# A change to a kernel

A Trainium2 kernel in raw Bass. Each change is traced through the code before it is run; then its result is given, and at the end why.

## The inputs

From the reference program:

~~~python
D_MODEL = 2048
BATCH = 1
SEQ = 256
DEPTH = 1
DEC_BATCH = 8
DEC_SEQ = 1
PAST_LEN = 2048
PAGE_SIZE = 128
S5_WIDTH = D_MODEL // 2
S5_GROUP = 16
S5_GROUPS = S5_WIDTH // S5_GROUP
S5_STATE = 64
HG_WIDTH = D_MODEL // 2
HG_HEAD_DIM = 128
HG_HEADS = HG_WIDTH // HG_HEAD_DIM
HG_CHUNK = 64
SPLIT_SIZES = (S5_WIDTH, HG_WIDTH, HG_WIDTH, HG_WIDTH, HG_WIDTH, D_MODEL, D_MODEL)
IN_COLS = sum(SPLIT_SIZES)
SPLIT_POINTS = tuple(np.cumsum(SPLIT_SIZES)[:-1].tolist())
N_GROUPS = 4
EXPERTS_PER_GROUP = 8
N_EXPERTS = N_GROUPS * EXPERTS_PER_GROUP
TOP_K = 2
D_EXPERT = 256
PLE_DIM = 256
DEEPNORM_ALPHA = (2 * DEPTH) ** 0.25
DEEPNORM_BETA = (8 * DEPTH) ** -0.25
LN_EPS = 1e-5
RMS_EPS = 1e-6
DT_MIN = 1e-3
DT_MAX = 1e-1
kernel_name = "s5_hgrn2_gated_parallel_hiermoe_decoder_step"
F32 = jnp.float32
~~~

The reference program's inputs, by name, type and shape:

~~~text
x_prompt: float32 [1, 256, 2048]
x_sample: float32 [8, 1, 2048]
p_prompt: float32 [1, 1, 256, 256]
p_sample: float32 [1, 8, 1, 256]
state_s5_re: float32 [1, 8, 64, 64]
state_s5_im: float32 [1, 8, 64, 64]
state_hgrn: float32 [1, 8, 8, 128, 128]
w_in: float32 [1, 2048, 9216]
s5_lambda_re: float32 [1, 64, 64]
s5_lambda_im: float32 [1, 64, 64]
s5_log_dt: float32 [1, 64]
s5_b_re: float32 [1, 64, 64, 16]
s5_b_im: float32 [1, 64, 64, 16]
s5_c_re: float32 [1, 64, 16, 64]
s5_c_im: float32 [1, 64, 16, 64]
s5_d: float32 [1, 1024]
s5_w_glu: float32 [1, 1024, 1024]
hg_lower_bounds: float32 [1, 1024]
hg_norm_gain: float32 [1, 128]
w_branch_a: float32 [1, 1024, 2048]
w_branch_b: float32 [1, 1024, 2048]
w_out: float32 [1, 2048, 2048]
ln1_gain: float32 [1, 2048]
ln1_bias: float32 [1, 2048]
w_group_router: float32 [1, 2048, 4]
b_group_router: float32 [1, 4]
w_expert_router: float32 [1, 2048, 32]
b_expert_router: float32 [1, 32]
w_exp_gate: float32 [1, 32, 2048, 256]
w_exp_up: float32 [1, 32, 2048, 256]
w_exp_down: float32 [1, 32, 256, 2048]
w_ple_proj: float32 [1, 256, 2048]
w_ple_gate: float32 [1, 2048, 2048]
ln2_gain: float32 [1, 2048]
ln2_bias: float32 [1, 2048]
~~~

## The kernel

This version passes the check below. Parts that the changes do not touch are left out, as marked.

~~~python
from contextlib import ExitStack
import numpy as np
import concourse.bass as bass
from concourse import mybir
F32 = mybir.dt.float32
F32R = mybir.dt.float32r
I32 = mybir.dt.int32
U32 = mybir.dt.uint32
ALU = mybir.AluOpType
ACT = mybir.ActivationFunctionType
AX_X = mybir.AxisListType.X
P = 128
D = 2048
KD = D // P
# ... lines 15 to 19 left out
KW = W // P
# ... lines 21 to 31 left out
PLANS = [[[0, 1, 2, 3], [4, 5, 6, 7]] + QUADS[:2] + PAIRS[4:6] + QUADS[2:]] + [PAIRS] * 4
# ... lines 33 to 42 left out
C_ID, C_LT, C_IO, C_MJ, C_MC, C_MB, C_CS = 0, 128, 256, 384, 388, 390, 392
# ... lines 44 to 46 left out
def shape_constants():
    r = np.arange(128)
    c = np.zeros((128, C_END), np.float32)
    c[:, C_ID:C_ID + 128] = np.eye(128)
# ... lines 51 to 64 left out
RD = 4
RH = 2
# ... lines 67 to 73 left out
def build(nc, t, outs):
    base = (nc.sbuf_base + 63) // 64 * 64
    end = nc.sbuf_usable_end
    R_CONST = base
    R_XT = R_CONST + 17920
# ... lines 79 to 81 left out
    R_RAW = R_GAB + 2 * KD * NT * 4
    R_HI = R_RAW + RD * 8192
    R_AR = R_HI + RH * 8192
    assert R_AR + 59520 <= end
    used_const = [R_CONST]
    def at(name, off, shape, dt=F32):
        return nc.alloc_sbuf_tensor_at(name, shape, dt, offset=off)
    def const(name, shape, dt=F32):
# ... lines 90 to 92 left out
        off = used_const[0]
        used_const[0] = off + (size + 31) // 32 * 32
        assert used_const[0] <= R_XT, name
        return at(name, off, shape, dt)
    ident = const("ident", [P, 128])
# ... lines 98 to 103 left out
    rowsel_at = used_const[0]
    rowsel = const("rowsel", [HG, HG, 128])
    masks_at = used_const[0]
    masks = const("masks", [P, 8, 128])
    dskip = const("dskip", [P, KW])
    gnorm = const("gnorm", [P, 1])
    lbraw = const("lbraw", [P, KW])
    lb = const("lb", [P, KW])
# ... lines 112 to 117 stand in the diff
    ab = const("ab", [P, 2, NST])
    mag = const("mag", [P, NST])
    stats = const("stats", [P, 3, 4, 6])
    mv = const("mv", [P, 3, 2])
    rstd = const("rstd", [P, 3])
    nmr = const("nmr", [P, 3])
    XT = at("XT", R_XT, [P, KD, NT])
    U = at("U", R_Z, [P, KW, NT])
    Q = at("Q", R_Z + ZSZ, [P, KW, NT])
# ... lines 127 to 133 left out
    raw = at("raw", R_RAW, [P, RD, 2048])
    lo = at("lo", R_RAW, [P, RD, 2048], F32R)
    hi = at("hi", R_HI, [P, RH, 2048], F32R)
# ... lines 137 to 196 left out
    plebuf = at("plebuf", sigtmp_at, [P, 4, NT])
# ... lines 198 to 205 left out
    outh = at("outh", R_AR + 16384, [P, 2, 512], F32R)
    outl = at("outl", R_AR + 20480, [P, 2, 512], F32R)
    Xg = at("Xg", R_Z + 24576, [P, KD, 256])
    mslot = [at(f"mslot{n}", off, [P, 2048]) for n, off in enumerate(
        [R_GAB + 8192 * q for q in range(4)] + [R_RAW + 8192 * q for q in range(4)] + [R_HI, R_HI + 8192])]
    gsil = at("gsil", masks_at, [P, FE])
    hid = at("hid", masks_at + 1024, [P, FE])
# ... lines 213 to 219 stand in the diff
    lnrow = at("lnrow", R_AR + 45568, [KD, 2, 128])
    wsum = at("wsum", R_AR + 46720, [P, 2, 36])
    wall = at("wall", R_AR + 47264, [P, 2, 36])
    diag = at("diag", sigtmp_at, [P, 2, NT])
    spread_ln = at("spread_ln", R_AR + 16384, [P, 2, NT])
    small_at = [rowsel_at]
# ... lines 226 to 268 left out
    with ExitStack() as ctx:
# ... lines 270 to 272 left out
        s_const, s_id, s_vec = sem("const_loaded"), sem("identity_loaded"), sem("vectors_loaded")
        s_x = [sem("x_left_loaded"), sem("x_right_loaded")]
        s_par, s_bc = sem("s5_params_loaded"), sem("s5_bc_loaded")
        ln_ld, p_ld, r_ld, ln2_ld = sem("ln1_loaded"), sem("p_loaded"), sem("router_loaded"), sem("ln2_loaded")
        landed = [sem(f"chunk_landed{s}") for s in range(RD)]
        m_land = [sem(f"expert_chunk_landed{n}") for n in range(RM)]
        hi_done, lo_done, chunk_used = sem("high_done"), sem("low_done"), sem("chunk_used")
# ... lines 280 to 282 left out
        misc_ready = sem("side_bank_ready")
# ... lines 284 to 296 left out
        outT, st_out = sem("states_transposed"), sem("stores_done")
# ... lines 298 to 315 left out
        ple_sum, ple_sig = sem("ple_gate_summed"), sem("ple_sigmoid_done")
# ... lines 317 to 324 left out
        def chunk(n):
            def view(w, kq, cb, nk, nc_):
                return w[0, kq * nk * 128:(kq + 1) * nk * 128, cb * nc_:(cb + 1) * nc_].rearrange(
# ... lines 328 to 336 left out
            return view(t["w_out"], (n - N_O) % 4, (n - N_O) // 4, 4, 512)
        def ahead_of(n):
            return (n + 1,) if n + 1 < N_END else ()
        s5_at = {}
        for tau in range(NST):
            c = 12 + 2 * tau if tau < 10 else 32 + (tau - 10) * 4 // 5
# ... lines 343 to 352 stand in the diff
        first_block = [sum(len(b) for b in BLOCKS[:rnd]) for rnd in range(len(BLOCKS))]
        def block_of(rnd, g):
            for blk, groups in enumerate(BLOCKS[rnd]):
                if g in groups:
                    return blk, groups.index(g), g == groups[-1]
        def next_block(rnd, g):
# ... lines 359 to 361 left out
        def ple_places(cb, kqs):
            for kq in kqs:
                m_at["pg", cb, kq] = len(m_size)
# ... lines 365 to 375 left out
        for rnd, plan in enumerate(PLANS):
            for g, experts in enumerate(plan):
                for s in range(4):
# ... lines 379 to 381 left out
                    if rnd == 0 and g in PLE_AT:
                        ple_places(PLE_AT[g], PLE_SLICE.get(s, ()))
                if g:
                    down_places(rnd, g - 1)
            down_places(rnd, len(plan) - 1)
# ... lines 387 to 399 left out
        def side_read(eng, name):
            n, b, use = misc[name]
# ... lines 402 to 413 left out
        def _(pe):
            ring = [4, 5, 6, 7]
            def side(name):
# ... lines 417 to 419 left out
                misc[name] = (len(misc), b, uses[b])
# ... lines 421 to 425 left out
            def mm(out, w, x, start, stop):
                return nc.tensor.matmul(out, w, x, start=start, stop=stop)
            def mm3(out, wh, wl, xh, xl, start, stop):
                mm(out, wh, xh, start, False)
                mm(out, wh, xl, False, False)
                return mm(out, wl, xh, False, stop)
            pe.wait_ge(s_id, 16)
            for k in range(KD):
                if k % (KD // 2) == 0:
                    pe.wait_ge(s_x[k // (KD // 2)], 48)
                b = side(("x", k))
                for tt, (t0, tn) in enumerate(TOK):
# ... lines 438 to 445 stand in the diff
                        cols = slice(k * 512 + m * 128, k * 512 + (m + 1) * 128)
                        first, stop = kq == 0 and k == 0, last_kq and k == nk - 1
                        kx = kq * nk + k
                        if xh is None:
                            ins = mm(bank[m][:, 0:NT], raw[:, slot, cols], xraw[:, kx], first, stop)
                        else:
                            ins = mm3(bank[m][:, 0:NT], hi[:, hslot, cols], lo[:, slot, cols],
                                      xh[:, kx], xl[:, kx], first, stop)
                    if last_kq and m < 3:
                        ins.then_inc(acc_ready, 1)
                ins.then_inc(chunk_used, 1)
# ... lines 457 to 481 left out
            def hgrn(hg, p):
                H0 = hg * HG
                if p == 0:
                    for c in range(2):
                        b = side(("v", hg, c))
                        for hh in range(HG):
                            last = nc.tensor.transpose(b[:, hh * 128:(hh + 1) * 128],
                                                       IV[:, H0 + hh, c * 128:(c + 1) * 128], ident[:, :])
                        last.then_inc(misc_ready, 1)
                    pe.wait_ge(h_k, hg + 1)
                    for name, src, h0 in (("sv", IV, H0), ("sk", kk, 0)):
                        b = side((name, hg))
                        for hh in range(HG):
                            last = nc.tensor.transpose(b[0:NB, hh * 128:(hh + 1) * 128],
                                                       src[:, h0 + hh, T:NT], ident[:, :])
# ... lines 497 to 513 left out
                if p == 8:
                    pe.wait_ge(h_kts, hg + 1)
                    for c in range(2):
                        b = side(("k", hg, c))
                        for hh in range(HG):
                            last = nc.tensor.transpose(b[:, hh * 128:(hh + 1) * 128],
                                                       kt[:, 0, hh, c * 128:(c + 1) * 128], ident[:, :])
# ... lines 521 to 565 left out
            for c in range(N_GLU):
                if c == 1:
                    pe.wait_ge(dt_wide, 1)
                    b = side("par")
                    for i in range(3):
                        last = nc.tensor.transpose(b[:, 32 * i:32 * i + 32], parnat[:, i, :],
                                                   ident[0:32, 0:32])
                    last.then_inc(misc_ready, 1)
                if c == 5 or c == 6:
                    pe.wait_ge(blk_ready, c - 4)
                    for ri in range(2):
                        for half in range(2):
                            b = side((c, ri, half))
                            for q in range(4):
                                k = half * 4 + q
                                last = nc.tensor.transpose(
                                    b[:, q * 128:(q + 1) * 128],
                                    yblk[:, ri].rearrange("p t c -> p (t c)")[:, k * 128:(k + 1) * 128],
                                    ident[:, :])
                            last.then_inc(misc_ready, 1)
                if c == 7:
                    b = side("s")
                    for q in range(4):
                        last = nc.tensor.transpose(b[:, q * 128:(q + 1) * 128], snat[:, q // 2, q % 2, :],
                                                   ident[:, :])
# ... lines 591 to 610 left out
                for tau in s5_at.get(c, []):
# ... lines 612 to 614 left out
                if c == S5_END:
# ... lines 616 to 618 left out
                    b = side("fin")
                    for ri in range(2):
                        last = nc.tensor.transpose(b[0:NST, ri * 128:(ri + 1) * 128], fin[:, ri, :],
                                                   ident[:, :])
                    last.then_inc(misc_ready, 1)
                    b = side("xso")
                    for q in range(4):
# ... lines 626 to 633 stand in the diff
                    pe.wait_ge(lo_done, split_count(c) + 1)
# ... lines 635 to 641 stand in the diff
                    if n - n0 < parts[1]:
                        pe.wait_ge(a_lo, parts[0] + kq)
                    pe.wait_ge(lo_done, split_count(n) + 1)
                    dense_chunk(n, blk, 4, kq, kq == kqs - 1, xh, xl, None, n % RD, split_count(n) % RH)
                    if after is not None and kq == 1 and blk > blk0:
                        after(blk - blk0 - 1)
                if after is not None:
# ... lines 649 to 658 left out
            for k in range(2):
                for tt, (t0, tn) in enumerate(TOK):
                    last = nc.tensor.transpose(b2[k][:, t0:t0 + tn], ptok[0:tn, tt, k * 128:(k + 1) * 128],
                                               ident[0:tn, 0:tn])
# ... lines 663 to 665 left out
            for i in range(2):
                last = nc.tensor.transpose(b[:, i * KD:(i + 1) * KD], lnrow[:, i, :], ident[0:KD, 0:KD])
            last.then_inc(misc_ready, 1)
            def raw_logits(j):
# ... lines 670 to 674 left out
                for J in range(4 * j, 4 * j + 4):
                    last = mm(bank[7][0:36, 0:NT], wrr[:, J], XT[:, J], J == 0, J == KD - 1)
                if j == 3:
                    last.then_inc(logT_done, 1)
            def to_tokens(name, src, ready):
                def go(j):
                    pe.wait_ge(ready, j + 1)
                    for tt, (t0, tn) in enumerate(TOK):
                        b = side((name, j, tt))
                        for q in range(4):
                            last = nc.tensor.transpose(b[0:tn, q * 128:(q + 1) * 128],
                                                       src[:, 4 * j + q, t0:t0 + tn], ident[:, :])
# ... lines 687 to 689 left out
            dense(N_O, N_END, BLK_O, 4, MH, ML, to_tokens("h", XT, hpre), parts=(6, 4))
            def logits_by_token():
                b = side("log")
                pe.wait_ge(logT_read, 1)
                for tt, (t0, tn) in enumerate(TOK):
                    last = nc.tensor.transpose(b[0:tn, tt * 36:(tt + 1) * 36], logT[:, t0:t0 + tn],
                                               ident[0:36, 0:36])
# ... lines 697 to 731 left out
            def ple_gate(cb, kq):
                c = m_at["pg", cb, kq]
                m_landed(pe, c)
                if cb == 0 and kq == 0:
                    pe.wait_ge(ht_done, KD)
                for m in range(4):
                    if kq == 0:
                        banks_free(m)
                    for k in range(4):
                        last = mm(bank[m][:, 0:NT], mslot[c % RM][:, k * 512 + m * 128:k * 512 + (m + 1) * 128],
                                  HT[:, 4 * kq + k], kq == 0 and k == 0, kq == 3 and k == 3)
                    if kq == 3 and m < 3:
# ... lines 744 to 757 left out
            def ple_tokens(cb):
                pe.wait_ge(ple_mul, 4 * cb + 4)
                for tt, (t0, tn) in enumerate(TOK):
                    b = side(("ple", cb, tt))
                    for q in range(4):
                        last = nc.tensor.transpose(b[0:tn, q * 128:(q + 1) * 128], plebuf[:, q, t0:t0 + tn],
                                                   ident[:, :])
# ... lines 765 to 771 left out
            def rest(j):
                for tt, (t0, tn) in enumerate(TOK):
                    b = side(("rest", j, tt))
                    for q in range(4):
                        last = nc.tensor.transpose(b[0:tn, q * 128:(q + 1) * 128], HT[:, 4 * j + q, t0:t0 + tn],
                                                   ident[:, :])
                    last.then_inc(misc_ready, 1)
            def slots(rnd, g):
# ... lines 780 to 785 left out
                for tt, (t0, tn) in enumerate(TOK):
                    last = nc.tensor.transpose(b[:, t0:t0 + tn], sel[tt], ident[0:tn, 0:tn])
# ... lines 788 to 836 left out
            def gate_up(rnd, g, between):
# ... lines 838 to 847 left out
                for s in range(4):
                    slot = [m_at["g", rnd, g, s, i] for i in range(ne)]
# ... lines 850 to 854 left out
                    for i in range(ne):
                        m_landed(pe, slot[i])
                    for k in range(4):
                        kx = 4 * s + k
                        for i in range(ne):
                            rows = slice(width * i, width * (i + 1))
                            x = place_in_block * 128 + width * i
                            w = mslot[slot[i] % RM].rearrange("p (i k f) -> p k i f", k=4, i=2)
# ... lines 863 to 867 left out
            def down(rnd, g, after=None):
# ... lines 869 to 871 left out
                for h, (n0, n1) in enumerate(pieces(rnd, g)):
                    if after is not None and h:
                        for nb in range(*pieces(rnd, g)[h - 1]):
                            after(nb)
                    slot = [m_at["d", rnd, g, h, i] for i in range(ne)]
                    for i in range(ne):
                        m_landed(pe, slot[i])
                    for nb in range(n0, n1):
                        banks_free(nb)
                        for j in range(2):
                            for i in range(ne):
                                rows = slice(width * i, width * (i + 1))
                                at_ = (j * (n1 - n0) + nb - n0) * 512
                                last = mm(bank[nb][rows, :], hidT[:, j, rows],
                                          mslot[slot[i] % RM][:, at_:at_ + 512], j == 0, j == 1)
                                if nb == n1 - 1 and j == 1:
                                    last.then_inc(m_used, 1)
                if after is not None:
# ... lines 890 to 892 left out
            def turn(rnd, g):
                b = side(("hid", rnd, g))
                pe.wait_ge(hid_done, first_group[rnd] + g + 1)
                for j in range(2):
                    last = nc.tensor.transpose(b[:, j * 128:(j + 1) * 128], hid[:, j * 128:(j + 1) * 128],
                                               ident[:, :])
                last.then_inc(misc_ready, 1)
            def expert_round(rnd):
# ... lines 901 to 906 left out
                for g in range(groups):
                    nxt = next_block(rnd, g)
                    def between(s):
# ... lines 910 to 916 left out
                        if nxt is not None:
# ... lines 918 to 925 left out
                        if rnd == 0 and g in PLE_AT:
                            for kq in PLE_SLICE.get(s, ()):
                                ple_gate(PLE_AT[g], kq)
# ... lines 929 to 934 left out
                        ple_tokens(PLE_AT[g])
                    turn(rnd, g)
                for nb in range(4):
                    scatter(rnd, groups - 2, nb)
                down(rnd, groups - 1, lambda nb: scatter(rnd, groups - 1, nb))
            def norm_rows(again):
                pe.wait_ge(ln2_ld, 32)
                for r in range(8):
                    b = side(("row", again, r))
                    mm(b[:, :], ident[0:8, r:r + 1].to_broadcast([8, 128]), ln2row[:, :], True, True).then_inc(
                        misc_ready, 1)
            expert_round(0)
            pe.wait_ge(flag_ready, 1)
            more = pe.value_load(flag[0:1, 0:1], min_val=0, max_val=1)
            with pe.If(more > 0):
                for rnd in range(1, len(PLANS)):
                    expert_round(rnd)
                norm_rows(1)
        @block.sync
# ... lines 954 to 959 stand in the diff
                    sp.dma_start(craw[:, i], t[n][0].rearrange("(k g) c n -> (g c) k n", g=8)).then_inc(s_bc, 16)
# ... lines 961 to 971 stand in the diff
                sp.dma_start(rowsel[:, :, :], cc[0:HG, C_RS:C_RS + 512].rearrange("p (h n) -> p h n", h=HG)).then_inc(
# ... lines 973 to 995 stand in the diff
                sp.dma_start(raw[:, n % RD, :].rearrange("p (k n) -> p k n", k=c.shape[1]), c).then_inc(
                    landed[n % RD], 16)
            def slot_free(c):
                if c >= RM:
                    sp.wait_ge(m_used, c - RM + 1)
                elif c < 4:
                    sp.wait_ge(a_lo, 9)
                elif c < 8:
                    sp.wait_ge(chunk_used, N_END - RD + c - 4 + 1)
                else:
                    sp.wait_ge(chunk_used, N_END - RH + c - 8 + 1)
            def ple_load(cb, kqs):
                for kq in kqs:
                    c = m_at["pg", cb, kq]
                    slot_free(c)
                    sp.dma_start(mslot[c % RM].rearrange("p (k n) -> p k n", k=4),
                                 t["w_ple_gate"][0].rearrange("(k p) n -> p k n", p=P)[
                                     :, 4 * kq:4 * kq + 4, cb * 512:(cb + 1) * 512]).then_inc(m_land[c % RM], 16)
# ... lines 1014 to 1019 left out
            def expert_round(rnd):
                plan = PLANS[rnd]
                number = {}
                def expert(g, i):
                    e = plan[g][i]
                    return bass.ds(e if e < FIXED else number[g][i], 1)
                def gate_up_load(g, s):
                    for i in range(len(plan[g])):
# ... lines 1028 to 1034 left out
                def down_load(g):
                    for h, (n0, n1) in enumerate(pieces(rnd, g)):
                        for i in range(len(plan[g])):
# ... lines 1038 to 1043 left out
                for g in range(len(plan)):
                    if plan[g][0] >= FIXED:
                        sp.wait_ge(order_ready, 1)
                        number[g] = [sp.value_load(order[0:1, e:e + 1], min_val=0, max_val=NEXP - 1)
                                     for e in plan[g]]
                    for s in range(4):
                        gate_up_load(g, s)
                        if rnd == 0 and g in PLE_AT:
# ... lines 1052 to 1062 stand in the diff
                for tt, (t0, tn) in enumerate(TOK):
                    dst = outs[0][0, t0:t0 + tn, :] if tt < 2 else outs[1].rearrange("b a d -> (b a) d")
                    for half in range(2 if tt < 2 else 1):
                        cs = slice(1024 * half, 1024 * (half + 1)) if tt < 2 else slice(0, D)
                        sp.wait_ge(f_out, 6 * again + (2 * tt + half + 1 if tt < 2 else 6))
                        sp.dma_start(dst[:, cs], ynorm[0:tn, tt, cs]).then_inc(y_out, 16)
            store_rows(0)
# ... lines 1070 to 1079 left out
        def _(pool):
            def state_view(x, h):
                return x[0, :, h].rearrange("b k v -> k b v")
            for k in range(KD):
                side_read(pool, ("x", k))
                nc.gpsimd.tensor_tensor(XL[:, k, :], XT[:, k, :], XH[:, k, :].bitcast(F32),
# ... lines 1086 to 1099 left out
            for ri in range(2):
                pool.dma_start(outs[2 + ri].rearrange("a b (t g) n -> (a b t) (g n)", g=2),
                               finT[:, ri, :]).then_inc(st_out, 16)
            pool.wait_ge(outT, 2)
            for ri in range(2):
                pool.dma_start(outs[5 + ri][0].rearrange("(r b) (t g) n -> (b t) r (g n)", r=2, g=2),
                               xs[:, ri, :].rearrange("p (r n) -> p r n", r=2)).then_inc(st_out, 16)
# ... lines 1107 to 1109 left out
            for h in range(HEADS):
# ... lines 1111 to 1113 left out
                if h + 2 < HEADS:
                    pool.wait_ge(misc_ready, misc[("o", hg, hh)][0] + 1)
                    pool.wait_ge(h_sto[h % 2], 16 * (h // 2 + 1))
                    pool.dma_start(stS[:, h % 2], state_view(t["state_hgrn"], h + 2)).then_inc(h_stq[h % 2], 16)
                if hh == HG - 1:
                    pool.wait_ge(h_fin, hg + 1)
                    pool.dma_start(outs[4][0, 0, hg * HG:(hg + 1) * HG].rearrange("h k v -> k h v"),
                                   Sf[:, :, :]).then_inc(st_out, 16)
# ... lines 1122 to 1126 left out
            with nc.allow_non_contiguous_dma(reason="router columns, a feature on each partition"):
                pool.dma_start(wrr[:, :, 0:4], t["w_group_router"][0].rearrange("(k p) g -> p k g", p=P)).then_inc(
                    r_ld, 16)
                pool.dma_start(wrr[:, :, 4:36],
                               t["w_expert_router"][0].rearrange("(k p) g -> p k g", p=P)).then_inc(r_ld, 16)
            pool.dma_start(rbias[:, 0:4], t["b_group_router"].to_broadcast([P, 4])).then_inc(r_ld, 16)
            pool.dma_start(rbias[:, 4:36], t["b_expert_router"].to_broadcast([P, 32])).then_inc(r_ld, 16)
# ... lines 1134 to 1139 stand in the diff
                nc.gpsimd.memset(sels[:, buf, :].bitcast(F32), 0.0).then_inc(zeroed, 1)
            pool.wait_ge(flag_ready, 1)
            for tt in range(3):
                nc.gpsimd.memset(atok[:, tt, :], 0.0).then_inc(zeroed, 1)
            pool.wait_ge(st_out, 16 * 6)
            for i in range(2):
                pool.wait_ge(h_sto[i], 16 * 4)
        @block.scalar
        def _(act):
            def side(name):
                n, b, use = misc[name]
                act.wait_ge(misc_ready, n + 1)
                return bank[b], misc_read[b]
# ... lines 1153 to 1158 stand in the diff
                s = split_count(n)
                act.wait_ge(landed[n % RD], 16 * (n // RD + 1))
                if s >= RH:
                    prev = n - RH if n - RH >= N_GLU or n < N_GLU else 4 * SPLIT_IN - RH + (n - N_GLU)
                    act.wait_ge(chunk_used, prev + 1)
                nc.scalar.activation(hi[:, s % RH, :], raw[:, n % RD, :], ACT.Copy).then_inc(hi_done, 1)
            def hgrn(hg, p):
                if p == 0:
                    for n, name in enumerate((("v", hg, 0), ("v", hg, 1), ("sv", hg), ("sk", hg))):
                        b, read = side(name)
                        if n < 2:
                            nc.scalar.activation(vtok[:, n].rearrange("p h v -> p (h v)"), b[:, :],
                                                 ACT.Copy).then_inc(read, 1)
                        else:
                            nc.scalar.activation((svtok, sktok)[n - 2][:, :], b[0:NB, :], ACT.Copy).then_inc(
                                read, 1)
                if p == 8:
                    for c in range(2):
                        b, read = side(("k", hg, c))
                        nc.scalar.activation(ktok[:, c].rearrange("p h v -> p (h v)"), b[:, :],
                                             ACT.Copy).then_inc(read, 1)
                if p == 9:
                    b, read = side(("S", hg, 0))
                    nc.scalar.activation(S0[:, :, :].rearrange("p h v -> p (h v)"), b[:, :],
                                         ACT.Copy).then_inc(read, 1)
                if 11 <= p <= 14:
                    hh = p - 11
                    b, read = side(("o", hg, hh))
                    nc.scalar.activation(O4[:, hh, :], b[:, 0:NT], ACT.Copy)
                    nc.scalar.activation(sq[:, hh, :], b[:, 0:NT], ACT.Square).then_inc(read, 1)
# ... lines 1189 to 1195 stand in the diff
                    high(c + 1)
                if c == 1:
                    act.wait_ge(ang_ready, 1)
                    nc.scalar.activation(par[:, 5], par[:, 4], ACT.Abs).then_inc(abs_done, 1)
                    nc.scalar.activation(par[:, 3], par[:, 3], ACT.Exp).then_inc(trig_done, 1)
                    act.wait_ge(lb_diff, 1)
                    nc.scalar.activation(lbraw[:, :], lbraw[:, :], ACT.Exp).then_inc(lb_exp, 1)
# ... lines 1203 to 1206 left out
                if c == 5 or c == 6:
                    for ri in range(2):
                        for half in range(2):
                            b, read = side((c, ri, half))
                            dst = (BBT, CT)[c - 5][:, ri, half * 4:half * 4 + 4, :].rearrange("p k n -> p (k n)")
                            nc.scalar.activation(dst, b[:, :], ACT.Copy,
                                                 scale=-1.0 if c == 6 and ri else 1.0).then_inc(read, 1)
                if c == 7:
                    b, read = side("s")
                    nc.scalar.activation(sT[:, :, :].rearrange("p r n -> p (r n)"), b[:, :], ACT.Copy).then_inc(
# ... lines 1217 to 1220 left out
                for hg, p in hg_at.get(c, []):
                    hgrn(hg, p)
                if c % 4 == 3:
                    for m in range(4):
# ... lines 1225 to 1239 left out
                        nc.scalar.activation(dst, src, ACT.Copy if z in (0, 3) else ACT.Sigmoid).then_inc(
                            acc_read[m], 1)
            def bulk(xh, xraw, ready):
                act.wait_ge(*ready)
                nc.scalar.activation(xh, xraw, ACT.Copy).then_inc(a_hi, 1)
            high(N_GLU)
            act.wait_ge(h_done, 1)
            act.wait_ge(st_out, 16 * 6)
# ... lines 1248 to 1250 left out
            for n in range(N_GLU, N_END):
                for ahead in ahead_of(n):
                    high(ahead)
# ... lines 1254 to 1267 left out
                if n == N_O:
                    for k in range(2):
                        b, read = side(f"p{k}")
                        nc.scalar.activation(pT[:, k, :], b[:, 0:NT], ACT.Copy).then_inc(read, 1)
                def to_htok(j):
                    for tt, (t0, tn) in enumerate(TOK):
                        b, read = side(("h", j, tt))
                        act.wait_ge(stat_done, 3 * j + tt + 1)
                        nc.scalar.activation(by_feature(htok[0:tn, tt, :])[:, 32 * j:32 * j + 32, :],
                                             b[0:tn, :].rearrange("p (f k) -> p f k", k=KD),
                                             ACT.Copy).then_inc(read, 1)
# ... lines 1279 to 1283 left out
                if n == N_END - 1:
                    to_htok(3)
                    act.wait_ge(logT_done, 1)
                    nc.scalar.activation(logT[:, :], bank[7][0:36, 0:NT], ACT.Copy).then_inc(logT_read, 1)
# ... lines 1288 to 1300 left out
            nc.scalar.activation(hS[0:NB], by_k(htok[0:NB, 2, :]), ACT.Copy).then_inc(h_high, 1)
            for tt in range(2):
                nc.scalar.activation(hH[:, tt], by_k(htok[:, tt, :]), ACT.Copy).then_inc(h_high, 1)
            act.wait_ge(ln_ld, 64)
            def features():
                for k in range(KD):
                    if k % 8 == 0:
                        act.wait_ge(ht_mul, 2 + k // 8 * 2)
                    nc.scalar.activation(HT[:, k, :], XT[:, k, :], ACT.Identity, bias=lnk[:, 1, k:k + 1],
                                         scale=lnk[:, 0, k:k + 1]).then_inc(ht_done, 1)
            def ple_sigmoid(cb):
                if cb:
                    act.wait_ge(misc_ready, misc["ple", cb - 1, 2][0] + 1)
# ... lines 1314 to 1319 left out
            def slots(rnd, g):
                b, read = side(("st", rnd, g))
                nc.scalar.activation(SelT[:, g % 2, :], b[:, 0:NT], ACT.Copy).then_inc(read, 1)
# ... lines 1323 to 1325 left out
                for i in range(ne):
                    rows = slice(width * i, width * (i + 1))
                    last = nc.scalar.activation(combg[rows, g % 2:g % 2 + 1], b[rows, i:i + 1], ACT.Copy)
# ... lines 1329 to 1337 left out
            def store(rnd, g):
                for nb in range(4):
                    down_done(act, rnd, g, nb)
                    if nb >= 2:
                        act.wait_ge(misc_ready, misc["sc", rnd, g, nb - 2, 2][0] + 1)
                    elif first_group[rnd] + g:
                        act.wait_ge(misc_ready, misc[("sc", *group_before(rnd, g), nb + 2, 2)][0] + 1)
                    else:
                        act.wait_ge(sel_ready, 2)
                    nc.scalar.activation(outh[:, nb % 2, :], bank[nb][:, :], ACT.Copy).then_inc(out_high, 1)
# ... lines 1348 to 1350 left out
            def turn(rnd, g):
                b, read = side(("hid", rnd, g))
                nc.scalar.activation(hidT[:, :, :].rearrange("p j s -> p (j s)"), b[:, 0:256], ACT.Copy).then_inc(
                    read, 1)
            def expert_round(rnd):
# ... lines 1356 to 1360 left out
                for g in range(groups):
                    nxt = next_block(rnd, g)
                    early = 6 if nxt is not None else 0
# ... lines 1364 to 1373 left out
                    for u in range(early, 8 if nxt is not None else early):
# ... lines 1375 to 1380 left out
            def norm_rows(again):
                for r in range(8):
# ... lines 1383 to 1385 left out
                    nc.scalar.activation(ln2[:, r // 4, (r % 4) * 512:(r % 4 + 1) * 512], b[:, :],
                                         ACT.Copy).then_inc(read, 1)
# ... lines 1388 to 1401 left out
        def _(dve):
# ... lines 1403 to 1410 left out
            def side(name):
                n, b, use = misc[name]
                dve.wait_ge(misc_ready, n + 1)
                return bank[b], misc_read[b]
            def low(n):
                s = split_count(n)
                dve.wait_ge(hi_done, s + 1)
                v.tensor_tensor(lo[:, n % RD, :], raw[:, n % RD, :], hi[:, s % RH, :].bitcast(F32),
                                ALU.subtract).then_inc(lo_done, 1)
            v.memset(ones[:, :], 1.0).then_inc(s_ones, 1)
            for k in range(KD):
# ... lines 1422 to 1427 stand in the diff
                settle()
                link(v.tensor_tensor(oml[:, :], oml[:, :], lbraw[:, :], ALU.mult))
                settle()
                link(v.tensor_tensor(lb[:, :], oml[:, :], oml[:, :], ALU.subtract))
                settle()
                link(v.tensor_scalar(oml[:, :], lb[:, :], -1.0, 1.0, ALU.mult, ALU.add))
# ... lines 1434 to 1503 left out
            def last_powers(i):
                w = LEVELS[-1]
                if i == 0:
                    dve.wait_ge(tab_done, 4 * (len(LEVELS) - 1))
                cr = Pr[:, :, w - 1:w].to_broadcast([P, NST, w])
                ci = Pi[:, :, w - 1:w].to_broadcast([P, NST, w])
                dst, x, y, op = ((Pr, cr, ci, ALU.subtract), (Pi, ci, cr, ALU.add))[i]
                new = dst[:, :, w:2 * w]
                link(v.tensor_tensor(ptmp[:, :, :], Pr[:, :, 0:w], x, ALU.mult))
                link(v.tensor_tensor(new, Pi[:, :, 0:w], y, ALU.mult))
                settle()
                link(v.tensor_tensor(new, ptmp[:, :, :], new, op))
                settle()
# ... lines 1517 to 1579 left out
            def s5_y(k):
                if k == 0:
                    dve.wait_ge(s_vec, 48)
                b, read = side(("y", k))
                v.scalar_tensor_tensor(out=U[:, k, :], in0=U[:, k, :], scalar=dskip[:, k:k + 1],
# ... lines 1585 to 1642 left out
            def spread(hg, hh):
                side_read(dve, ("sv", hg))
                v.tensor_tensor(svblk[:, :, :],
                                svtok[:, hh * 128:(hh + 1) * 128].unsqueeze(1).to_broadcast([NB, NB, 128]),
                                ident[0:NB, 0:NB].unsqueeze(2).to_broadcast([NB, NB, 128]),
                                ALU.mult).then_inc(h_blk, 1)
            def hgrn(hg, p):
                H0 = hg * HG
                if p == 0:
# ... lines 1652 to 1663 left out
                    if hg:
                        dve.wait_ge(st_out, 16 * 5)
# ... lines 1666 to 1722 left out
                if p == 15:
                    for hh in range(HG):
                        b, read = side(("rb", hg, hh))
                        h = H0 + hh
                        v.scalar_tensor_tensor(out=O4[:, hh, :], in0=O4[:, hh, :], scalar=gnorm[:, 0:1],
                                               in1=b[:, 0:NT], op0=ALU.mult, op1=ALU.mult).then_inc(read, 1)
                        side_read(dve, ("rb", hg, hh))
                        link(v.tensor_tensor(G[:, h, :], G[:, h, :], O4[:, hh, :], ALU.mult))
# ... lines 1731 to 1737 stand in the diff
                if c == 0:
                    dve.wait_ge(dt_exp, 1)
                    v.tensor_copy(parnat[:, 2, :].rearrange("t (g n) -> t g n", g=2),
                                  dtn[:, :].unsqueeze(2).to_broadcast([NST, 2, 64])).then_inc(dt_wide, 1)
                if c == 1:
                    params_1()
                    dve.wait_ge(s_vec, 48)
                    v.tensor_tensor(lbraw[:, :], lbraw[:, :], lbraw[:, :], ALU.subtract).then_inc(lb_diff, 1)
                if c == 2:
                    params_2()
                if c == 3:
                    dve.wait_ge(s_const, 16 * 5)
                    input_matrix()
                if c == 5:
                    output_matrix()
                if c == 8:
# ... lines 1754 to 1761 stand in the diff
                        s5_y(tau // 4 - 1)
                if c == S5_END:
                    s5_y(KW - 1)
                    b, read = side("fin")
                    v.tensor_copy(finT[:, :, :].rearrange("p r n -> p (r n)"), b[0:NST, 0:256]).then_inc(read, 1)
                    side_read(dve, "fin")
                    v.memset(told, 0.0).then_inc(outT, 1)
# ... lines 1769 to 1772 left out
                for hg, p in hg_at.get(c, []):
                    hgrn(hg, p)
# ... lines 1775 to 1782 left out
            low(N_GLU)
# ... lines 1784 to 1942 left out
            def select(rnd, blk):
                plan = PLANS[rnd]
                groups = BLOCKS[rnd][blk]
                if blk >= 2:
                    dve.wait_ge(misc_ready, misc["cg", rnd, BLOCKS[rnd][blk - 2][-1]][0] + 1)
                n, width = 128 * len(groups), 128 // len(plan[groups[0]])
                ne = n // width
                buf, es = blk % 2, slice(plan[groups[0]][0], plan[groups[0]][0] + ne)
# ... lines 1951 to 1969 left out
            for n in range(N_GLU, N_END):
                for ahead in ahead_of(n):
                    low(ahead)
# ... lines 1973 to 2013 left out
                if N_O <= n and (n - N_O) % 4 == 3:
                    for m in range(4):
                        J = n - N_O - 3 + m
                        summed(dve, BLK_O + J // 4, m)
                        v.scalar_tensor_tensor(out=XT[:, J, :], in0=XT[:, J, :], scalar=ALPHA,
# ... lines 2019 to 2065 left out
            def diagonals():
                for i, scalar in enumerate((rstd, nmr)):
                    for tt, (t0, tn) in enumerate(TOK):
                        last = v.tensor_scalar(diag[0:tn, i, t0:t0 + tn], ident[0:tn, 0:tn], scalar[0:tn, tt:tt + 1],
# ... lines 2070 to 2075 left out
            def h_lows():
                dve.wait_ge(h_high, 3)
                dve.wait_ge(misc_ready, misc["ga", 0, 0, 7][0] + 1)
# ... lines 2079 to 2088 left out
            def features():
                for i in range(2):
                    side_read(dve, ("spread", i))
                for half in range(2):
                    x = XT[:, 8 * half:8 * half + 8, :]
# ... lines 2094 to 2106 left out
            def ple_add(cb):
                for tt, (t0, tn) in enumerate(TOK):
                    b, read = side(("ple", cb, tt))
                    cs = slice(cb * 512, (cb + 1) * 512)
                    v.tensor_tensor(atok[0:tn, tt, cs], atok[0:tn, tt, cs], b[0:tn, :], ALU.add).then_inc(read, 1)
                for tt in range(3):
                    side_read(dve, ("ple", cb, tt))
# ... lines 2114 to 2158 left out
            def expert_round(rnd):
                groups = len(PLANS[rnd])
                if rnd:
# ... lines 2162 to 2167 left out
                    dve.wait_ge(misc_ready, misc["cg", rnd - 1, len(PLANS[rnd - 1]) - 1][0] + 1)
                    select(rnd, 0)
                    select(rnd, 1)
                for g in range(groups):
# ... lines 2172 to 2179 left out
                    if nxt is not None and nxt + 1 < len(BLOCKS[rnd]):
# ... lines 2181 to 2255 left out
_INS = ["x_prompt", "x_sample", "p_prompt", "p_sample", "state_s5_re", "state_s5_im", "state_hgrn", "w_in",
        "s5_lambda_re", "s5_lambda_im", "s5_log_dt", "s5_b_re", "s5_b_im", "s5_c_re", "s5_c_im", "s5_d",
        "s5_w_glu", "hg_lower_bounds", "hg_norm_gain", "w_branch_a", "w_branch_b", "w_out", "ln1_gain",
        "ln1_bias", "w_group_router", "b_group_router", "w_expert_router", "b_expert_router", "w_exp_gate",
        "w_exp_up", "w_exp_down", "w_ple_proj", "w_ple_gate", "ln2_gain", "ln2_bias"]
# ... lines 2261 to 2275 left out
~~~

## The check

Each version is built for the chip and then run in the instruction-level simulator with its race detector on. The run must end, and the outputs must be finite and agree with the reference within bounds. A version can fail by a data race, a semaphore race, a deadlock, NaN or inf, wrong values, a read of memory that it has not written, or a refusal by the build. The simulator fills memory that was never written with NaN and refuses most reads of bytes that still belong to an earlier tile. The race detector takes semaphore waits and drains, with what follows from them, as order. Queue order serves between TensorE's matmuls and transposes, except in the row-tile case below; on another engine it does not order a compute instruction's write after an earlier compute instruction's read, whatever the distance. It also counts as data races, when nothing orders them, two engines on one PSUM bank and 32-partition quadrant, reads included; two matmuls from different row tiles of one tiling mode into one bank and quadrant; and two Pool instructions in which different Q7 cores both read or both write the same 16 partitions, the cores being counted from each operand's start partition. A wait on an engine's compute instruction covers its earlier compute instructions. Most reads of SBUF or PSUM bytes last written under another tensor's name are refused, padding included.

## Change 1, to the kernel above

~~~diff
--- before.py
+++ after.py
@@ -112,6 +112,7 @@
     oml = const("oml", [P, KW])
     sigtmp_at = used_const[0]
     sigtmp = const("sigtmp", [P, 2, NT])
+    xs_at = used_const[0]
     xs = const("xs", [P, 2, 256])
     fin = const("fin", [P, 2, NST])
     finT = const("finT", [NST, 2, 128])
@@ -213,7 +214,7 @@
     hidT = at("hidT", masks_at + 2048, [P, 2, 128])
     combg = at("combg", masks_at + 3072, [P, 2])
     ln2 = at("ln2", R_Z + 24576, [P, 2, D])
-    ln2row = at("ln2row", sigtmp_at, [8, 512])
+    ln2row = at("ln2row", xs_at, [8, 512])
     ynorm = at("ynorm", R_GAB, [P, 3, D])
     logT = at("logT", R_Z + 40960, [36, NT])
     wrb = at("wrb", R_AR + 43264, [P, KD, 36])
@@ -343,10 +344,12 @@
             s5_at.setdefault(c, []).append(tau)
         S5_END = 32 + 21 * 4 // 5 + 1
         hg_at = {}
-        steps = [0, 1, 1.7, 2.4, 3.1, 3.8, 4.5, 5.2, 6, 6, 6.8, 7.4, 8, 8.6, 9.2, 10]
+        steps = [0, 1, 1.75, 2.5, 3.25, 4, 4.75, 5.25, 5.75, 6.25, 6.75, 7.5, 8.25, 9, 9.75, 10.5]
+        hg_quarter = {}
         for hg in range(2):
             for p, at_ in enumerate(steps):
                 hg_at.setdefault(S5_END + 1 + int(at_ + 11 * hg), []).append((hg, p))
+                hg_quarter[hg, p] = int(4 * at_) % 4
         misc = {}
         uses = {4: 0, 5: 0, 6: 0, 7: 0}
         first_group = [sum(len(p) for p in PLANS[:rnd]) for rnd in range(len(PLANS))]
@@ -438,8 +441,10 @@
                     last = nc.tensor.transpose(b[:, t0:t0 + tn], xtok[0:tn, tt, k * 128:(k + 1) * 128],
                                                ident[0:tn, 0:tn])
                 last.then_inc(misc_ready, 1)
-            def dense_chunk(n, blk, nk, kq, last_kq, xh, xl, xraw, slot, hslot):
+            def dense_chunk(n, blk, nk, kq, last_kq, xh, xl, xraw, slot, hslot, ahead=None):
                 for m in range(4):
+                    if ahead is not None:
+                        ahead(m)
                     if kq == 0 and blk >= 1:
                         pe.wait_ge(acc_read[m], blk)
                     for k in range(nk):
@@ -626,8 +631,10 @@
                         last = nc.tensor.transpose(b[:, q * 128:(q + 1) * 128],
                                                    xs[:, q // 2, (q % 2) * 128:(q % 2 + 1) * 128], ident[:, :])
                     last.then_inc(misc_ready, 1)
-                for hg, p in hg_at.get(c, []):
-                    hgrn(hg, p)
+                def steps_of_quarter(m):
+                    for hg, p in hg_at.get(c, []):
+                        if hg_quarter[hg, p] == m:
+                            hgrn(hg, p)
                 if c < 4:
                     pe.wait_ge(xt_done, 4 * c + 4)
                 if is_split(c):
@@ -635,7 +642,7 @@
                     dense_chunk(c, c // 4, 4, c % 4, c % 4 == 3, XH, XL, None, c % RD, split_count(c) % RH)
                 else:
                     pe.wait_ge(landed[c % RD], 16 * (c // RD + 1))
-                    dense_chunk(c, c // 4, 4, c % 4, c % 4 == 3, None, None, XT, c % RD, 0)
+                    dense_chunk(c, c // 4, 4, c % 4, c % 4 == 3, None, None, XT, c % RD, 0, steps_of_quarter)
             def dense(n0, n1, blk0, kqs, xh, xl, after=None, parts=(0, 0)):
                 for n in range(n0, n1):
                     kq, blk = (n - n0) % kqs, blk0 + (n - n0) // kqs
@@ -954,6 +961,11 @@
         def _(sp):
             cc = t["consts"]
             def small_inputs():
+                with nc.allow_non_contiguous_dma(reason="three short vectors, a feature on each partition"):
+                    sp.dma_start(dskip[:, :], t["s5_d"][0].rearrange("(k p) -> p k", p=P)).then_inc(s_vec, 16)
+                    sp.dma_start(lbraw[:, :], t["hg_lower_bounds"][0].rearrange("(k p) -> p k", p=P)).then_inc(
+                        s_vec, 16)
+                    sp.dma_start(gnorm[:, :], t["hg_norm_gain"][0].rearrange("(k p) -> p k", p=P)).then_inc(s_vec, 16)
                 for i, n in enumerate(("s5_b_re", "s5_b_im")):
                     sp.dma_start(braw[:, i], t[n][0].rearrange("(t g) n c -> (g n) t c", g=2)).then_inc(s_bc, 16)
                 for i, n in enumerate(("s5_c_re", "s5_c_im")):
@@ -961,11 +973,6 @@
                 for i, n in enumerate(("state_s5_re", "state_s5_im")):
                     sp.dma_start(snat[:, i], t[n][0].rearrange("(r b) (t g) n -> (b t) r (g n)", r=2, g=2)).then_inc(
                         s_bc, 16)
-                with nc.allow_non_contiguous_dma(reason="three short vectors, a feature on each partition"):
-                    sp.dma_start(dskip[:, :], t["s5_d"][0].rearrange("(k p) -> p k", p=P)).then_inc(s_vec, 16)
-                    sp.dma_start(lbraw[:, :], t["hg_lower_bounds"][0].rearrange("(k p) -> p k", p=P)).then_inc(
-                        s_vec, 16)
-                    sp.dma_start(gnorm[:, :], t["hg_norm_gain"][0].rearrange("(k p) -> p k", p=P)).then_inc(s_vec, 16)
                 sp.dma_start(lowtri[:, :], cc[:, C_LT:C_LT + 128]).then_inc(s_const, 16)
                 sp.dma_start(iota[:, :], cc[:, C_IO:C_IO + 128]).then_inc(s_const, 16)
                 sp.dma_start(small[:, :], cc[:, C_MJ:C_MJ + 24]).then_inc(s_const, 16)
@@ -973,23 +980,19 @@
                     s_const, 16)
                 sp.dma_start(masks[:, :, :], cc[:, C_MASK:C_END].rearrange("p (h n) -> p h n", h=8)).then_inc(
                     s_const, 16)
+            sp.dma_start(ident[:, :], cc[:, C_ID:C_ID + 128]).then_inc(s_id, 16)
             for i in range(2):
                 cs = slice(i * D // 2, (i + 1) * D // 2)
                 sp.dma_start(xtok[:, 0:2, cs], t["x_prompt"][0][:, cs].rearrange("(t p) d -> p t d", p=P)).then_inc(
                     s_x[i], 32)
                 sp.dma_start(xtok[0:NB, 2, cs], t["x_sample"].rearrange("b a d -> (b a) d")[:, cs]).then_inc(
                     s_x[i], 16)
-            sp.dma_start(ident[:, :], cc[:, C_ID:C_ID + 128]).then_inc(s_id, 16)
             sp.dma_start(dtn[:, :], t["s5_log_dt"][0].rearrange("(t g) -> t g", g=2)).then_inc(s_par, 16)
             for i, n in enumerate(("s5_lambda_re", "s5_lambda_im")):
                 sp.dma_start(parnat[:, i, :], t[n][0].rearrange("(t g) n -> t (g n)", g=2)).then_inc(s_par, 16)
-            sp.wait_ge(s_x[0], 48)
             for n in range(N_END):
-                if n == 1:
+                if n == 3:
                     small_inputs()
-                    sp.wait_ge(s_x[1], 48)
-                if n == 2:
-                    sp.wait_ge(landed[0], 16)
                 if n >= RD:
                     sp.wait_ge(chunk_used, n - RD + 1)
                 c = chunk(n)
@@ -1052,11 +1055,6 @@
                             ple_load(PLE_AT[g], PLE_SLICE.get(s, ()))
                     if g:
                         down_load(g - 1)
-                    if rnd == 0 and g == len(plan) - 1:
-                        sp.wait_ge(misc_ready, misc["ple", 3, 2][0] + 1)
-                        for i, n in enumerate(("ln2_gain", "ln2_bias")):
-                            sp.dma_start(ln2row[4 * i:4 * i + 4, :], t[n][0].rearrange("(r n) -> r n", r=4)).then_inc(
-                                ln2_ld, 16)
                 down_load(len(plan) - 1)
             expert_round(0)
             def store_rows(again):
@@ -1134,6 +1132,9 @@
             for i, n in enumerate(("ln1_gain", "ln1_bias")):
                 pool.dma_start(ln1[:, i, :], t[n][0].rearrange("(p k) -> p k", p=P)).then_inc(ln_ld, 16)
                 pool.dma_start(lnrow[:, i, :], t[n][0].rearrange("(k p) -> k p", p=P)).then_inc(ln_ld, 16)
+            pool.wait_ge(st_out, 16 * 4)
+            for i, n in enumerate(("ln2_gain", "ln2_bias")):
+                pool.dma_start(ln2row[4 * i:4 * i + 4, :], t[n][0].rearrange("(r n) -> r n", r=4)).then_inc(ln2_ld, 16)
             pool.wait_ge(chunk_used, N_END)
             nc.gpsimd.memset(hS[:, :, :].bitcast(F32), 0.0).then_inc(zeroed, 1)
             for buf in range(2):
@@ -1153,6 +1154,9 @@
             for k in range(KD):
                 b, read = side(("x", k))
                 nc.scalar.activation(XH[:, k, :], b[:, 0:NT], ACT.Copy).then_inc(xh_done, 1)
+                if k == 7:
+                    act.wait_ge(landed[0], 16)
+                    nc.scalar.activation(hi[:, 0, :], raw[:, 0, :], ACT.Copy).then_inc(hi_done, 1)
             act.wait_ge(s_par, 48)
             nc.scalar.activation(dtn[:, :], dtn[:, :], ACT.Exp).then_inc(dt_exp, 1)
             def high(n):
@@ -1189,7 +1193,6 @@
                 if p == 14:
                     act.wait_ge(h_ms, hg + 1)
                     nc.scalar.activation(rr[:, 1, :], rr[:, 0, :], ACT.Sqrt).then_inc(h_sqrt, 1)
-            high(0)
             for c in range(N_GLU):
                 blk = c // 4
                 if c + 1 < 4 * SPLIT_IN:
@@ -1422,6 +1425,8 @@
                 b, read = side(("x", k))
                 dve.wait_ge(xh_done, k + 1)
                 v.tensor_copy(XT[:, k, :], b[:, 0:NT]).then_inc(read, 1)
+                if k == 9:
+                    low(0)
             def lower_bounds():
                 dve.wait_ge(lb_exp, 1)
                 link(v.reciprocal(oml[:, :], lbraw[:, :]))
@@ -1731,7 +1736,6 @@
                     settle()
                     if hg == 1:
                         v.memset(told, 0.0).then_inc(h_done, 1)
-            low(0)
             for c in range(N_GLU):
                 if c + 1 < 4 * SPLIT_IN:
                     low(c + 1)
@@ -1754,8 +1758,8 @@
                     spread_u()
                 if c == 9:
                     sample_states()
-                if c in (7, 10):
-                    last_powers((c - 7) // 3)
+                if c in (10, 11):
+                    last_powers(c - 10)
                 for tau in s5_at.get(c, []):
                     s5(tau)
                     if tau % 4 == 1 and tau > 4:
~~~

### Trace

1. Hunks in order.
   - `xs_at` is recorded in front of `xs`, and `ln2row` moves from `sigtmp_at` to `xs_at`.
   - `steps` gets quarter fractions and `hg_quarter` is added.
   - `dense_chunk` takes `ahead`. PE's HGRN steps run inside the unsplit chunk, one quarter per `m`.
   - The `s_vec` DMAs go first in `small_inputs`. `ident` is loaded first, the SP waits on `s_x` and `landed[0]` go, and `small_inputs` moves from n=1 to n=3.
   - The `ln2row` load leaves SP, with its wait on `misc["ple", 3, 2]`. Pool issues it after `st_out >= 64`.
   - High 0 moves into ACT's x loop at k=7, and low 0 into DVE's at k=9.
   - `last_powers` moves from c=7, 10 to c=10, 11.

2. The start on SP. Removed waits are `s_x[0] >= 48`, `s_x[1] >= 48` and `landed[0] >= 16`. Could chunk 0 overwrite something that x still needs? The old waits covered only the landing of x and of chunk 0, not PE's transposes of `xtok`, so they never protected a reader of `xtok`. PE still takes `s_id >= 16` and `s_x[...] >= 48` itself. Each `s_x[i]` sums 32+16=48, a total that needs both DMAs. Slot 0 is reloaded at n=4 only after `chunk_used >= 1`. These hold.

3. High 0 and low 0. ACT at k=7 waits `landed[0] >= 16`, writes `hi[:, 0, :]` and takes `hi_done` to 1. SP issues chunk 0 with no wait in front now, so ACT cannot block for ever. DVE at k=9 calls `low(0)`, defined above the loop; it waits `hi_done >= 1` and raises `lo_done` to 1. ACT's k=7 needs only PE's x transpose 7, whose bank (4 to 7) was last used at k=3, read on both engines before that. `split_count(0)` should be 0, matching slot 0. The old calls are removed, so the counts stay the same. No cycle appears.

4. The quartered HGRN steps. `S5_END` is 32+16+1=49, so the first step is at c=50. The last is 50+int(10.5+11)=71, the same last chunk as 50+int(10+11)=71 before. Quarters are 0 to 3 from `int(4 * at_) % 4`: 1.75 gives 3, 2.5 gives 2, 5.25 gives 1. Adding 11 does not change the fraction. Does a split chunk lose its steps? The split branch passes no `ahead`. `is_split` is left out, but `c + 1 < 4 * SPLIT_IN` and the prefix form indicate that the early chunks are split, whereas the steps begin at 50. Nothing printed makes 50 a split chunk.

5. Could this interleave deadlock? At c=52, kq=0, PE at m=1 waits `acc_read[1] >= 13`. ACT gives that in its c=51 turn, before its c=52 steps. A step at c=51, m=3 precedes the end of PE's block; ACT at c=51 runs its steps before reading the accumulators, and DVE does the same at its own c. PE serves each request before the block ends, so they progress. `side` numbers follow PE's traced order, with consumers looking them up by name. Step bodies are partly left out.

6. `last_powers`. Call 0 at c=10 and call 1 at c=11 precede `s5(0)` at c=12 (c = 12 + 2·0). Call 1 reads `Pr[:, :, 0:w]` and its column w-1, which call 0 does not change, since it writes w:2w. Whether `ptmp` or `sample_states` uses other bytes is in left-out lines. The move puts the second half one chunk before its first use, still on DVE before the c=12 turn.

7. Pool's new wait `st_out >= 64`. Stores are finT 2, xs 2, Sf 2, six in all, 96. Could the Sf stores supply the 64 while an xs store is unfinished? DVE at hg=1, p=0 waits `st_out >= 16 * 5`; at that time only five are issued, because the sixth needs `h_fin >= 2`, which DVE gives later. Pool passed `h_fin >= 2` before issuing the sixth. The first five are therefore complete on Pool's path, and 64 is already exceeded. The xs stores are finished, so the DMA does not overwrite bytes they still read.

8. The bytes of `ln2row`. NT is 256+8=264. `sigtmp` [P,2,264] takes 2112 bytes, which is 66·32, so `xs_at = sigtmp_at + 2112`. `xs` takes 2·256·4=2048 bytes, and `ln2row` [8,512] also takes 2048, so it fits exactly over `xs`: bytes 2112 to 4160 from `sigtmp_at`, on partitions 0 to 7. `diag` [P,2,264] ends at 2112 and does not touch it.

9. Is another tensor laid there? `plebuf = at("plebuf", sigtmp_at, [P, 4, NT])` takes 4·264·4=4224 bytes, 0 to 4224. `plebuf[:, 2]` is 2112 to 3168 and `plebuf[:, 3]` is 3168 to 4224. They cover the whole of `ln2row`. The removed wait `misc["ple", 3, 2]` was what kept the load behind PE's last reads of `plebuf`.

10. Timing of the two. Pool issues the `ln2row` DMAs before `pool.wait_ge(chunk_used, N_END)`. `plebuf` is filled for cb=0..3 in round 0, after all the dense chunks, then read by `ple_tokens` after `ple_mul >= 4 * cb + 4`. Does an engine writing `plebuf` wait for `ln2_ld`? Its one printed wait is PE's `pe.wait_ge(ln2_ld, 32)` in `norm_rows`. In the passing code that wait could only be met after the last PLE transposes, so the row reads come after PLE. Pool does not wait for `ln2_ld` either, so its later `zeroed` increments do not cover the DMA. The Trainium skill's page on DMA says that only the full completion semaphore shows that data landed. The ACT/DVE write of `plebuf[:, 2]` at cb=0 is thus unordered against the DMA write of the same bytes: a write-write data race.

11. What follows if it went on: PE in `norm_rows` would read `ln2row` bytes last written as `plebuf`, a refusal of the other kind, and the norm gain would be wrong. That read comes after PLE, later than the first `plebuf` write. The exact lines writing `plebuf` are left out, but `ple_tokens` transposes all q in 0..3, so all four parts are written.

12. Forecast. The start-up moves, the quarter steps and the `st_out` wait close. The overlap of `ln2row` with `plebuf` does not: first met should be the unordered write of `plebuf[:, 2:4]` against the `ln2row` DMA, a data race, with the stale-name read behind it.

Verdict before the run: it fails with a data race (chance of passing: 4 in 100).

### Result

The version failed with a data race.

~~~text
RaceCondition: Single-core race (core 0)
WRITE(plebuf_138) without proper synchronization with prior op WRITE(ln2row_164) that updates ln2_loaded to 16, but this WRITE only waited on ln2_loaded >= 0. The prior op is SDMA packets on SWDGE queue 0 (qPoolDynamic) engines 0,1,2,3 (#32 on engine 0).
Prior Instruction I-24910 :  PL DMACopy wait:S[stores_done]>=64 out=[dt.float32@ln2row_164_set:[[512, 4], [1, 512]]] in=[dt.float32@in_ln2_gain_set:[[512, 4], [1, 512]]] queue=qPoolDynamic mode=Copy oob_is_err=True cce_op=AluOpType.bypass single_packet=False ant_dge_precooked=False  update:S[ln2_loaded]+=16
Current Instruction I-25626 : ACT Activation wait:S[ple_gate_summed]>=3 out=[dt.float32@plebuf_138_set+528:[[1056, 128], [1, 264]]] in=[dt.float32@bank2_set:[[512, 128], [1, 264]], 0, 1, 0] func=ActivationFunctionType.Sigmoid  update:S[ple_sigmoid_done]++1
~~~

## Trying a fix

Steps 9 and 10 found it: ACT's I-25626 writes `plebuf_138` at element 528, byte 2112, where Pool's I-24910 loads `ln2row_164`. It waits only `ple_gate_summed >= 3`, and `ln2_loaded >= 0`. The load must follow the last PLE transposes; Pool can wait once `atok` is cleared.

~~~diff
--- before.py
+++ after.py
@@ -1133,7 +1133,4 @@
                 pool.dma_start(ln1[:, i, :], t[n][0].rearrange("(p k) -> p k", p=P)).then_inc(ln_ld, 16)
                 pool.dma_start(lnrow[:, i, :], t[n][0].rearrange("(k p) -> k p", p=P)).then_inc(ln_ld, 16)
-            pool.wait_ge(st_out, 16 * 4)
-            for i, n in enumerate(("ln2_gain", "ln2_bias")):
-                pool.dma_start(ln2row[4 * i:4 * i + 4, :], t[n][0].rearrange("(r n) -> r n", r=4)).then_inc(ln2_ld, 16)
             pool.wait_ge(chunk_used, N_END)
             nc.gpsimd.memset(hS[:, :, :].bitcast(F32), 0.0).then_inc(zeroed, 1)
@@ -1144,4 +1141,7 @@
                 nc.gpsimd.memset(atok[:, tt, :], 0.0).then_inc(zeroed, 1)
             pool.wait_ge(st_out, 16 * 6)
+            pool.wait_ge(misc_ready, misc["ple", 3, 2][0] + 1)
+            for i, n in enumerate(("ln2_gain", "ln2_bias")):
+                pool.dma_start(ln2row[4 * i:4 * i + 4, :], t[n][0].rearrange("(r n) -> r n", r=4)).then_inc(ln2_ld, 16)
             for i in range(2):
                 pool.wait_ge(h_sto[i], 16 * 4)
~~~

The `misc_ready` wait follows every PE read of `plebuf`, and those follow its writes through `ple_mul`; `st_out` at 96 covers `xs`. All `zeroed` increments precede the new wait, so Pool holds back no PLE work. `ln2_ld` still totals 32. The load stays off SP. The remaining risk is another late tensor over `xs_at` in left-out lines, or a fault of the start-up or quarter-step hunks that this race hid. Chance of passing: 86 in 100.

The patched version passed the check.

The run confirms that loading `ln2row` behind `misc["ple", 3, 2]` removes the race; the patched version was not run on a chip. The patch cures the fault and keeps the load on Pool and the rows at `xs_at`. It gives up the early issue, and with it the overlap with the dense chunks. The bytes just past 4224 from `sigtmp_at` hold other tensors, `finT`, `ab` and `stats` among them. No run tested the other hunks alone.

## Why change 1 failed

The deciding rule is in the DMA page of the Trainium skill: the full completion count is what shows that a DMA has landed. Nothing on the path of ACT's sigmoid write waited for it. Before the change SP issued the load behind `misc["ple", 3, 2]`, so PE's last transposes of `plebuf` came first and the two could share bytes.

A chip would be harmed (not run): an early DMA has its rows overwritten by `plebuf` before `norm_rows` reads them, and a late one damages `plebuf`.

The trace in hindsight. The forecast was right. Steps 8 to 10 decided it and hold.

Step 4 leaned on the left-out `is_split`, step 5 on partly unprinted step bodies, and step 6 on unprinted uses of `ptmp`. The patched version keeps these hunks, so its pass settles those doubts for the simulator. Step 7 judged a load issued after `st_out` at 64. The patched version issues it after 96, so its pass does not test that step.

The second fault, in step 11, is the read of `ln2row` bytes last written as `plebuf`. It was not run, and the patched version does not have it, since the load now writes the rows after the last use of `plebuf`.

To carry over. When a load is issued earlier, or its buffer is moved onto a dead tensor, add up the byte ranges of every alias placed from a nearby base, such as `plebuf` at `sigtmp_at`. Then check that every other writer and reader of those bytes is still ordered against the load, above all those that a removed wait had kept apart from it.
